# A change to a kernel

A Trainium2 kernel in raw Bass. Each change is traced through the code before it is run; then its result is given, and at the end why.

## The inputs

From the reference program:

~~~python
D_MODEL = 1024
BATCH = 1
SEQ = 256
DEPTH = 2
N_MIXERS = 2
CONV_WIDTH = 3
ATTN_GROUPS = ((128, 1), (512, 4), (2048, 16))
N_GROUPS = len(ATTN_GROUPS)
HEADS_PER_GROUP = 5
HEAD_DIM = 64
ATTN_WIDTH = N_GROUPS * HEADS_PER_GROUP * HEAD_DIM
ROPE_THETA = 10000.0
D_FF = 2816
N_EXPERTS = 8
TOP_K = 2
D_FF_EXPERT = 2816
RMS_EPS = 1e-6
N_EVEN = (DEPTH + 1) // 2
N_ODD = DEPTH // 2
GRID_W = 64
NA_HEADS = 4
SW_HEADS = 6
SW_KV_HEADS = 2
AX_HEADS = 6
AX_KV_HEADS = 2
MIX_WIDTH = (NA_HEADS + SW_HEADS + AX_HEADS) * HEAD_DIM
NA_WIN_ROWS = 8
NA_WIN_COLS = 16
SW_RADIUS = 128
BLOCK = 128
T5_BUCKETS = 32
T5_MAX_DIST = 128
FFN_HIDDEN = ((8 * D_MODEL + 3 * 256 - 1) // (3 * 256)) * 256
IN_SPLITS = (NA_HEADS * HEAD_DIM, NA_HEADS * HEAD_DIM, NA_HEADS * HEAD_DIM,
             SW_HEADS * HEAD_DIM, SW_KV_HEADS * HEAD_DIM, SW_KV_HEADS * HEAD_DIM,
             AX_HEADS * HEAD_DIM, AX_KV_HEADS * HEAD_DIM, AX_KV_HEADS * HEAD_DIM)
IN_WIDTH = sum(IN_SPLITS)
def setup_inputs(seed=0):
    out = dict(first_inputs(seed))
    for name, value in second_inputs(seed + 1).items():
        if name != "x":
            out[name + "_2"] = value
    return out
def setup_inputs(seed=0):
    import zlib
    import numpy as np
    out = dict(_drawn_inputs(seed))
    spreads = {}
    factors = {'g_attn_2': 8.0,
     'rpb_na_2': 5.952,
     'sink_sw_2': 8.0,
     't5_table_2': 7.857,
     'gq_ax_2': 8.0,
     'gk_ax_2': 8.0,
     'g_group_2': 8.0,
     'g_ffn_2': 8.0,
     'g_final_2': 5.45}
    for name, (base, spread) in spreads.items():
        noise = np.random.default_rng([zlib.crc32(name.encode()), seed]).standard_normal(out[name].shape)
        drawn = base * np.exp(spread * noise) if base else spread * noise
        out[name] = __import__('jax').numpy.asarray(drawn.astype(out[name].dtype))
    for name, factor in factors.items():
        out[name] = (out[name] * factor).astype(out[name].dtype)
    return out
~~~

## The kernel

This version passes the check below. Parts that the changes do not touch are left out, as marked.

~~~python
import math
from contextlib import ExitStack
import concourse.bass as bass
import numpy as np
from concourse import mybir
F32 = mybir.dt.float32
F32R = mybir.dt.float32r
I32 = mybir.dt.int32
U32 = mybir.dt.uint32
ALU = mybir.AluOpType
ACT = mybir.ActivationFunctionType
AXX = mybir.AxisListType.X
P = 128
S = 256
T = S // P
D = 1024
DC = D // P
F = 2816
FW = 256
STEPS = F // FW
# ... lines 21 to 25 left out
H1 = 15
HG = 5
W1 = H1 * HD
QKV1 = 3 * W1
QKV2 = 2048
H2 = 16
# ... lines 32 to 43 left out
MOD_W = 1024
MOD_SLOTS = 4
MOD_COLS, MOD_GATE = 2 * DC, DC
N_CONV_IN, N_CONV_OUT = 0, 24
N_FFN0 = 32
N_QKV1 = N_FFN0 + FFN_UNITS
N_WO1 = N_QKV1 + 24
N_MOE = N_WO1 + W1 // KR
assert N_MOE % R == 0 and N_MOE % H == 0 and FFN_UNITS % R == 0 and FFN_UNITS % H == 0
N_IN2, N_WO2, N_FFN2 = 0, 16, 24
LAYER_UNITS = N_FFN2 + FFN_UNITS
V_NORM, V_C, V_CONV, V_GA, V_GF, V_GG, V_ROWS = 0, 32, 48, 72, 88, 104, 120
C_ID, C_ONE, C_LT, C_IO, C_I8, C_FREQ, C_COS, C_SIN = 0, 128, 256, 384, 512, 520, 552, 616
C_W = 680
def ffn_order():
    order = []
    for j in range(STEPS + 2):
        if j < STEPS:
            order += [("gu", j, u) for u in range(4)]
        if j >= 2:
            order += [("down", j - 2, u) for u in range(FK)]
    return order
ORDER = ffn_order()
POS = {key: k for k, key in enumerate(ORDER)}
def mod_order():
    order = []
    for m in range(8):
        order += [(m, False, k, third) for k in range(DC) for third in range(2)]
        order += [(m, True, k, 2) for k in range(DC)]
    return order
MOD_ORDER = mod_order()
MOD_IN_CONV = MOD_GATE + MOD_COLS
# ... lines 76 to 81 stand in the diff
ROWS_NORMED = 20
HEAD_ORDER = (10, 1, 0, 11, 12, 3, 2, 13, 14, 5, 4, 15, 6, 7, 8, 9)
BIASED = [h for h in HEAD_ORDER if h < 10]
def spread(total, count, k):
    return (k + 1) * total // count - k * total // count if k < count else 0
def constants():
    c = np.zeros((P, C_W), np.float32)
    c[:, C_ID:C_ID + P] = np.eye(P)
    c[:, C_ONE:C_ONE + P] = 1.0
    c[:, C_LT:C_LT + P] = np.triu(np.ones((P, P)), 1)
    c[:, C_IO:C_IO + P] = np.arange(P)
    c[:, C_I8:C_I8 + E] = np.arange(E)
    c[:, C_FREQ:C_FREQ + 32] = np.float32(10000.0) ** (-np.arange(0, HD, 2, dtype=np.float32) / HD)
    freq = np.float32(10000.0) ** (-np.arange(0, 32, 2, dtype=np.float32) / 32)
    t = np.arange(S)
    ang = np.stack([(t // GW).astype(np.float32)[:, None] * freq, (t % GW).astype(np.float32)[:, None] * freq], 1)
    for at, f in ((C_COS, np.cos), (C_SIN, np.sin)):
        c[:, at:at + 64] = f(ang).astype(np.float32).reshape(T, P, 32).transpose(1, 0, 2).reshape(P, 64)
    q, k = np.arange(S)[:, None], np.arange(S)[None, :]
    masks = [(k <= q) & (q - k <= 128), (k <= q) & ((q - k) % 4 == 0), (k <= q) & ((q - k) % 16 == 0)]
    qc, kc = q % GW, k % GW
    start = np.clip(qc - 8, 0, GW - 16)
    masks.append((kc >= start) & (kc < start + 16))
    m = np.where(np.stack(masks), 0.0, NEG).astype(np.float32)
    m = np.ascontiguousarray(m.reshape(4, T, P, S).transpose(2, 0, 1, 3))
    rel = (S - 1) - np.arange(REL)
    n = np.abs(rel)
    nf = np.maximum(n, 8).astype(np.float32)
    large = 8 + (np.log(nf / np.float32(8)) / np.float32(math.log(16)) * 8).astype(np.int32)
    bucket = (rel > 0) * 16 + np.where(n < 8, n, np.minimum(large, 15))
    hot = np.zeros((33, REL), np.float32)
    hot[bucket, np.arange(REL)] = 8.0
# ... lines 114 to 119 left out
def build(nc, g, out, ctx):
    def sb(name, shape, dt=F32):
        return ctx.enter_context(nc.sbuf_tensor(name, shape, dt))
    def sem(name):
        return ctx.enter_context(nc.semaphore(name))
# ... lines 125 to 130 left out
    silu_c = sb("silu_c", [P, 16])
# ... lines 132 to 136 left out
    mod_ab = sb("mod_ab", [P, 2, 2, DC])
    mod_acc = sb("mod_acc", [P, 3 * D])
    mod_in = sb("mod_in", [P, MOD_SLOTS, MOD_W])
# ... lines 140 to 145 left out
    xstat = sb("head_stats", [P, 3, T, H2])
    ale = sb("head_weights", [P, T, H2])
# ... lines 148 to 152 left out
    rwf = sb("router_in", [P, DC, E])
    rwh = sb("router_high", [P, DC, E], F32R)
    rwl = sb("router_low", [P, DC, E], F32R)
# ... lines 156 to 175 left out
    hf = ex("hT_whole", [P, DC, S])
    rank = ex("ranks", [P, T, 2 * E + 1])
    gts = ex("gates", [P, T, 2 * E])
    now = ex("rank_gate_now", [P, 2, T])
    rt = ex("router_tmp", [P, 16, T, E])
    ridx = ex("router_idx", [P, T, E], U32)
    experts.close()
    mixers_again = ExitStack()
    mixers_again.enter_context(nc.sbuf_tensor("mixer_region", [P, T * QKV1 + 16 * S + 3 * T * S + 2 * T * S + 8 * P], F32))
    ctx.enter_context(mixers_again)
    ps = ctx.enter_context(nc.psum_tensor("ps", [P, 8, 512], F32))
    ident = table[:, C_ID:C_ID + P]
    ones = table[:, C_ONE:C_ONE + P]
    scratch = nc.dram_tensor("t5_by_distance", (6, REL), F32).ap()
    rpb_rev = nc.dram_tensor("rpb_reversed", (2 * 4 * 15, 31), F32).ap()
    class Flow:
        def __init__(self, k):
            self.raw_in = [sem(f"raw_in{k}_{i}") for i in range(R)]
            self.hi = sem(f"unit_high{k}")
            self.lo = sem(f"unit_split{k}")
            self.used = sem(f"unit_used{k}")
            self.silu = sem(f"silu_done{k}")
            self.act = sem(f"act_done{k}")
            self.tr = sem(f"actT_in_psum{k}")
            self.ath = sem(f"actT_high{k}")
            self.atl = sem(f"actT_split{k}")
    fa, fb = Flow("A"), Flow("B")
    s_table, s_x, s_pos, s_hotb, s_t5 = sem("table_in"), sem("x_in"), sem("pos_in"), sem("buckets_in"), sem("t5_in")
    s_vec = [sem(f"vec_in{i}") for i in range(7)]
    s_small = [sem(f"small_in{i}") for i in range(4)]
    s_vz, s_vt, s_cols, s_sc = sem("vecs_zeroed"), sem("vecsT_in_psum"), sem("cols_ready"), sem("silu_c_ready")
    s_bz = sem("t5_in_psum")
    s_rpi, s_rpr, s_bs, s_bw = sem("rpb_in"), sem("rpb_turned"), sem("t5_in_sbuf"), sem("t5_in_dram")
    s_az, s_bias = sem("mod_cols_zeroed"), sem("mod_cols_bias_in")
    s_gz, s_gbias = sem("mod_gate_zeroed"), sem("mod_gate_bias_in")
# ... lines 211 to 216 stand in the diff
    s_part, s_res = sem("proj_part_in_psum"), sem("residual_rows_added")
    s_sq, s_rstd, s_xna = sem("squares_summed"), sem("rstd_ready"), sem("xn_scalar_half")
    s_haf = sem("hT_whole_out")
    s_cva, s_cvd, s_cy, s_cyT = sem("conv_bc_out"), sem("conv_v_out"), sem("conv_w2_term"), sem("conv_done")
    s_qa, s_qd, s_q = sem("qkv_tile0_out"), sem("qkv_tile1_out"), sem("qkv_ready")
    s_qtp, s_qte = sem("qkT_in_psum"), sem("qkT_out")
    s_sc_ps, s_max, s_exp = sem("scores_in_psum"), sem("max_ready"), sem("exp_done")
    s_ptp, s_pte, s_pv = sem("probT_in_psum"), sem("probT_out"), sem("pv_in_psum")
    s_y, s_yTp, s_yTh, s_yTl = sem("y_ready"), sem("yT_in_psum"), sem("yT_high"), sem("yT_split")
    s_mask = sem("masks_in")
    s_bin = [sem("bias_in0"), sem("bias_in1")]
    s_al, s_ale = sem("lse_ready"), sem("lse_exp_done")
    s_rot = sem("rope_angles"), sem("rope_tables")
    s_fg, s_fgu = sem("final_gain_in"), sem("final_gain_used")
    s_now = sem("rank_gate_copied")
    s_rw, s_rwh, s_rws = sem("router_in_s"), sem("router_high_s"), sem("router_split_s")
    s_hb, s_hbe = sem("h_back_in_psum"), sem("h_tokens_ready")
    s_lg, s_le, s_lex, s_msk, s_rk, s_flag = (sem(n) for n in (
        "logits_in_psum", "top2_gap", "top2_exp", "route_masks", "ranks_in_psum", "passes_ready"))
    s_hot, s_gat, s_xeh, s_xel = sem("gather_hot_ready"), sem("gathered"), sem("xe_high"), sem("xe_split")
    s_hTp, s_hTe = sem("hotT_in_psum"), sem("hotT_out")
    s_yh, s_yl, s_scat, s_macc = sem("y_high_done"), sem("y_split"), sem("scattered"), sem("moe_added")
    s_mz = sem("moe_zeroed")
    s_fin, s_store = sem("rows_finished"), sem("stored")
    kp = lambda w: w.rearrange("(k p) n -> p k n", p=P)
    def blocks_source(w, width):
        v = kp(w)
        return lambda n: (v[:, 2 * (n % 4):2 * (n % 4) + 2, (n // 4) * width:(n // 4 + 1) * width], 2, width)
    def rows_source(w, rows=P):
        v = w.rearrange("(k p) n -> p k n", p=rows)
        return lambda n: (v[:, n, :], 1, D)
    def issue_unit(eng, f, n0, k, it, src, rows=P, moe_end=0):
# ... lines 249 to 321 left out
    def norm_gain(m):
        at = V_NORM + 8 * m if m < 4 else (V_GA, V_GF)[(m - 4) % 2] + 8 * ((m - 4) // 2)
        return cols[:, at:at + DC]
    def split_ahead(j):
        if j <= STEPS:
            at = POS["gu", j, 3] + 1 if j < STEPS else POS["down", STEPS - 2, 0]
            return min(at + LEAD, FFN_UNITS)
# ... lines 329 to 335 left out
    def _(sp):
        sp.dma_start(table[:, :], g["c_table"]).then_inc(s_table, 16)
        mod_at, gain_gone = [0], []
        def mods(n):
            for q in range(mod_at[0], mod_at[0] + n):
                m, _, k, third = MOD_ORDER[q]
                w = mod_source(m)[0]
                if q >= MOD_SLOTS:
                    sp.wait_ge(s_mused, q - MOD_SLOTS + 1)
                if q >= MOD_BEFORE_SECOND and q % MOD_SLOTS == 0 and not gain_gone:
                    sp.wait_ge(s_fgu, 1)
                    gain_gone.append(q)
                sp.dma_start(mod_in[:, q % MOD_SLOTS, :], w[k * P:(k + 1) * P, third * MOD_W:(third + 1) * MOD_W])\
                    .then_inc(s_min[q % MOD_SLOTS], 16)
            mod_at[0] += n
        def phase(f, n0, count, src, it=0, rows=P, between=0, moe_end=0):
            for k in range(count):
                issue_unit(sp, f, n0, k, it, src(k), rows, moe_end)
                mods(spread(between, min(count, MOD_OVER_FFN), k))
# ... lines 355 to 361 left out
        mods(MOD_COLS)
        phase(fa, N_CONV_IN, 24, blocks(g["conv_w_in"][0], 512), between=MOD_IN_CONV)
        phase(fa, N_CONV_OUT, 8, rows_of(g["conv_w_out"][0]))
        phase(fa, N_FFN0, FFN_UNITS, ffn_source(g["ffn_w_gate"][0], g["ffn_w_up"][0], g["ffn_w_down"][0]),
              between=MOD_GATE + MOD_COLS)
        phase(fa, N_QKV1, 24, blocks(g["attn_w_qkv"][0], 480), between=MOD_GATE + MOD_COLS)
        phase(fa, N_WO1, W1 // KR, rows_of(g["attn_w_o"][0], KR), rows=KR)
        mods(MOD_GATE + MOD_COLS)
# ... lines 370 to 379 left out
        with sp.If(more > 0):
            with sp.Fori(E, 2 * E) as it:
                experts_pass(it, it - E)
        with sp.Else():
            sp.nop()
        sp.wait_ge(s_mused, MOD_BEFORE_SECOND)
        sp.dma_start(mod_in[:, 0, :], g["final_g"].partition_broadcast(P)).then_inc(s_fg, 16)
        for l in range(2):
            n0 = l * LAYER_UNITS
            phase(fb, n0 + N_IN2, 16, lambda k: blocks(g["w_in_2"][l], 512)(4 * ORDER_IN2[k // 4] + k % 4),
                  between=MOD_GATE, moe_end=N_MOE + E * FFN_UNITS + E * FFN_UNITS * more)
            phase(fb, n0 + N_WO2, 8, rows_of(g["w_o_2"][l]))
            mods(MOD_COLS)
            phase(fb, n0 + N_FFN2, FFN_UNITS,
                  ffn_source(g["w_gu_2"][l][:, 0:F], g["w_gu_2"][l][:, F:2 * F], g["w_down_2"][l]),
                  between=MOD_GATE + (MOD_COLS if l == 0 else 0))
        sp.wait_ge(s_mused, len(MOD_ORDER))
        sp.dma_start(mod_in[:, 0, :], g["g_final_2"].partition_broadcast(P)).then_inc(s_fg, 16)
        for t in range(T):
            sp.wait_ge(s_fin, t + 1)
            sp.dma_start(out.rearrange("b (t p) d -> p (b t) d", p=P)[:, t, :], x[:, t, :]).then_inc(s_store, 16)
        sp.wait_ge(s_store, 16 * T)
    @block.gpsimd
    def _(pool):
        pool.memset(vecs, 0.0).then_inc(s_vz, 1)
        pool.wait_ge(s_vz, 1)
        rows = [(V_NORM, 32, g["norm_g"].rearrange("a b (k p) -> (a b k) p", p=P)),
                (V_C, 8, g["c"].rearrange("a (k p) -> (a k) p", p=P)),
                (V_C + 8, 8, g["c_2"].rearrange("a (k p) -> (a k) p", p=P)),
                (V_CONV, 24, g["conv_w"].rearrange("a i (k p) -> (a i k) p", p=P)),
                (V_GA, 16, g["g_attn_2"].rearrange("a (k p) -> (a k) p", p=P)),
                (V_GF, 16, g["g_ffn_2"].rearrange("a (k p) -> (a k) p", p=P)),
# ... lines 412 to 417 stand in the diff
                pool.wait_ge(s_mred, m)
# ... lines 419 to 424 stand in the diff
            pool.wait_ge(s_gz, m + 1)
            pool.dma_start(mod_acc[0:1, 2 * D:3 * D], bias[:, 2 * D:3 * D]).then_inc(s_gbias, 16)
            if m == 0:
                pool.dma_start(gains[:, :, 0, :], g["gq_ax_2"].partition_broadcast(P)).then_inc(s_small[0], 16)
                pool.dma_start(gains[:, :, 1, :], g["gk_ax_2"].partition_broadcast(P)).then_inc(s_small[1], 16)
                pool.dma_start(sinks[:, :, :], g["sink_sw_2"].partition_broadcast(P)).then_inc(s_small[2], 16)
    def mods_done(m, gate):
        return m * (MOD_COLS + MOD_GATE) + MOD_COLS + (MOD_GATE if gate else 0)
    HT = lambda s: 8 * s
    def head_list(second):
        heads = []
        if not second:
            for h in range(H1):
                heads.append((h // 2, h % 2, 8 + h // 2, h % 2, 2 * W1 + h * HD))
            return heads
        for h in range(4):
            heads.append((h // 2, h % 2, 2 + h // 2, h % 2, 512 + h * HD))
        for grp, (c0, v0) in enumerate(((4, 1280), (8, 1920))):
            for h in range(6):
                kv = h // 3
                same = kv == h % 2
                heads.append((c0 + h // 2, h % 2, c0 + 3 if same else 12 + grp, h % 2, v0 + kv * HD))
        return heads
    def key_tiles(second, qt):
        return T if second or qt else 1
    def head_order(second):
        return HEAD_ORDER if second else tuple(range(H1))
    HEADS_BEFORE = [0, H1, H1 + H2]
    YT0 = [0, 5, 9]
    TRANS = [16, 14, 14]
    TRANS_BEFORE = [0, 8, 15]
    @block.tensor
    def _(pe):
# ... lines 458 to 466 left out
        def sum_cols(m):
            pe.wait_ge(s_mused, mods_done(m, False))
            if m == 0:
                pe.wait_ge(s_cols, 1)
            for c in range(2 * DC):
                last = pe.matmul(ps[:, 7, c:c + 1], mod_acc[:, c * P:(c + 1) * P], ones[:, 0:1], start=True, stop=True)
            last.then_inc(s_mred, 1)
        def sum_gate(m):
            pe.wait_ge(s_mused, mods_done(m, True))
            for half in range(2):
                at = 2 * D + half * 512
                last = pe.matmul(ps[:, 4 + half, :], ones, mod_acc[:, at:at + 512], start=True, stop=True)
            last.then_inc(s_gred, 1)
        def normed_T(s):
            if s:
                pe.wait_ge(s_mga, s)
            for t, banks in ((0, (0, 1)), (1, (0, 1)), (0, (2,)), (1, (2,)), (0, (3,)), (1, (3,))):
                for b in banks:
# ... lines 485 to 490 left out
                    for c in (b, b + 4):
                        at = (c // 4) * S + t * P
                        last = pe.transpose(ps[:, 4 + b, at:at + P], xn[:, t, c * P:(c + 1) * P], ident)
                    if t == 1:
                        last.then_inc(s_htp, 1)
        def conv_in():
            for n in range(24):
# ... lines 498 to 505 left out
                for ci in range(4):
                    bank = 2 * (nb % 2) + ci // 2
                    dst = ps[:, bank, (ci % 2) * S:(ci % 2 + 1) * S]
                    for kk in range(2):
# ... lines 510 to 512 left out
                        last = product(pe, dst, wh, wl, hTh[:, k, :], hTl[:, k, :],
                                       start=(k == 0 and ci % 2 == 0), stop=k == DC - 1, skip_group_check=True)
# ... lines 515 to 539 left out
        def project_in(f, n0, nblocks, width, s, q0):
            for b in range(nblocks):
# ... lines 542 to 544 left out
                for kpair in range(4):
                    n = n0 + 4 * b + kpair
                    pe.wait_ge(f.lo, n + 1)
                    for t in range(T):
                        for kk in range(2):
# ... lines 550 to 552 left out
                            last = product(pe, ps[:, 2 * (b % 2) + t, 0:width],
# ... lines 554 to 556 left out
                                           start=k == 0, stop=k == DC - 1)
                    last.then_inc(f.used, 1)
        def qk_transposes(a):
# ... lines 560 to 564 left out
            for pair in range(TRANS[a] // 2):
# ... lines 566 to 568 left out
                for i in range(2):
                    c = 2 * pair + i
                    for t in range(T):
                        at = i * S + t * P
                        dst = ps[:, 4 + pair % 4, at:at + P]
# ... lines 574 to 587 left out
        def attention(a):
# ... lines 589 to 595 left out
            for p in range(pairs + 2):
# ... lines 597 to 607 left out
                for j in pair(p - 1):
# ... lines 609 to 611 left out
                    for qt in range(T):
                        for kt in range(key_tiles(second, qt)):
                            at = (qt * key_tiles(second, 0) + kt) * P
                            last = pe.transpose(ps[:, 6 + j % 2, at:at + P],
# ... lines 616 to 629 left out
        def y_transposes(a):
            w = KR if a == 0 else P
            chunks = W1 // KR if a == 0 else DC
            pe.wait_ge(s_y, a + 1)
            for pair in range(chunks // 2):
                if pair >= 4:
                    pe.wait_ge(s_yTl, 2 * YT0[a] + 2)
                for i in range(2):
                    c = 2 * pair + i
                    for t in range(T):
                        at = i * S + t * P
                        last = pe.transpose(ps[0:w, 4 + pair % 4, at:at + P], xn[:, t, c * w:(c + 1) * w], ident)
                last.then_inc(s_yTp, 1)
        def swiglu(f, n0, step0, tiles, it=0, first=(), hooks=None, gate=None):
            units, steps = FFN_UNITS * it, STEPS * it
            for j in range(STEPS + 2):
                if j < STEPS:
                    if j == 0:
                        for sm, v in first:
# ... lines 649 to 651 left out
                    for u in range(4):
                        n = n0 + POS["gu", j, u]
                        pe.wait_ge(f.lo, n + 1 + units)
                        for t in range(tiles):
                            for kk in range(2):
# ... lines 657 to 659 left out
                                last = product(pe, ps[:, gu_bank(j, tiles) + t, :],
# ... lines 661 to 663 left out
                                               start=k == 0, stop=k == DC - 1)
# ... lines 665 to 667 left out
                if 1 <= j <= STEPS:
# ... lines 669 to 672 left out
                    for t in range(tiles):
                        for kk in range(FK):
                            at = kk * S + t * P
                            last = pe.transpose(ps[:, 6, at:at + P], act[:, t, kk * P:(kk + 1) * P], ident)
# ... lines 677 to 679 left out
                if j == STEPS and gate is not None:
                    sum_gate(gate)
# ... lines 682 to 708 left out
            if gate in (1, 5):
                sum_cols(gate + 1)
# ... lines 711 to 716 left out
        project_out(fa, N_CONV_OUT, DC, P, lambda k: (s_cyT, 1))
        normed_T(1)
        first_ht = HT(1)
        swiglu(fa, N_FFN0, 0, T, gate=1)
# ... lines 721 to 731 left out
        for t in range(T):
            for c in range(DC):
# ... lines 734 to 737 left out
        for t in range(T):
            for c in range(DC):
                last = product(pe, ps[:, 7, t * E:(t + 1) * E], hTh[:, c, t * P:(t + 1) * P],
                               hTl[:, c, t * P:(t + 1) * P], rwh[:, c, :], rwl[:, c, :],
                               start=c == 0, stop=c == DC - 1)
# ... lines 743 to 752 left out
        def gather(value):
            pe.wait_ge(s_hot, value)
            for c in range(DC):
# ... lines 756 to 773 left out
        def expert(it):
# ... lines 775 to 782 left out
            swiglu(fa, N_MOE, STEPS, 1, it, first=[(s_xel, it + 1), (fa.act, STEPS + STEPS * it)],
# ... lines 784 to 798 left out
        for l in range(2):
# ... lines 800 to 813 left out
            project_out(fb, n0 + N_WO2, DC, P, lambda k: (s_yTl, 2 * YT0[1 + l] + k + 1))
            normed_T(s + 1)
            first_ht = HT(s + 1)
            swiglu(fb, n0 + N_FFN2, l * STEPS, T, gate=s + 1)
    @block.scalar
    def _(ac):
# ... lines 820 to 830 left out
        ac.activation(silu_c[:, :], cols[:, V_C:V_C + 16], ACT.Silu).then_inc(s_sc, 1)
# ... lines 832 to 843 left out
        def hT_high(s):
            ac.wait_ge(s_mcol, s + 1)
            for c in range(DC):
# ... lines 847 to 887 left out
        def attention(a, f, n_out, rows=P):
# ... lines 889 to 891 left out
            for p in range((n + 1) // 2):
                pair = range(2 * p, min(2 * p + 2, n))
                for i in pair:
# ... lines 895 to 901 left out
                    if second and h < 10 and BIASED.index(h) + 2 < 10:
                        bias_load(a, BIASED.index(h) + 2)
# ... lines 904 to 934 left out
        def yT_high(a):
            w = KR if a == 0 else P
            chunks = W1 // KR if a == 0 else DC
# ... lines 938 to 969 left out
        ac.activation(hTh[:, 0:DC, :].rearrange("p a b -> p (a b)"), cT, ACT.Copy).then_inc(s_cy, 1)
# ... lines 971 to 1002 left out
        ac.activation(ale[:, :, 0:H1], ale[:, :, 0:H1], ACT.Exp, scale=0.125).then_inc(s_ale, 1)
# ... lines 1004 to 1015 left out
        def xe_high(v):
            ac.wait_ge(s_gat, v)
            ac.activation(hTh[:, 0:DC, 0:P], ps[:, 2:4, :].rearrange("p a (c s) -> p (a c) s", c=4), ACT.Copy)\
# ... lines 1019 to 1088 left out
    def _(ve):
# ... lines 1090 to 1094 left out
        def rsqrt(v, y, b, done=None):
            link(ve.tensor_scalar(b.bitcast(I32), v.bitcast(I32), 1, None, ALU.arith_shift_right))
            link(ve.tensor_scalar(y.bitcast(I32), b.bitcast(I32), -1.0, float(0x5F3759DF), ALU.mult, ALU.add))
            for i in range(3):
                link(ve.scalar_tensor_tensor(out=b, in0=y, scalar=-0.5, in1=v, op0=ALU.mult, op1=ALU.mult))
                link(ve.tensor_tensor(b, b, y, ALU.mult))
                last = ve.scalar_tensor_tensor(out=y, in0=b, scalar=1.5, in1=y, op0=ALU.add, op1=ALU.mult)
                if i < 2 or done is None:
                    link(last)
                else:
                    last.then_inc(done[0], 1)
                    ve.wait_ge(*done)
        ve.memset(qkT[32:33, 0, 0:6], 1.0)
        ve.wait_ge(s_vt, 1)
        ve.tensor_copy(cols[:, :], ps[:, 7, 0:V_ROWS]).then_inc(s_cols, 1)
        ve.wait_ge(s_rpi, 16)
        ve.tensor_copy(qkv[0:120, 640:671], qkv[0:120, 600:631][:, ::-1]).then_inc(s_rpr, 1)
        ve.wait_ge(s_pos, 16)
        ve.wait_ge(s_table, 16)
        link(ve.tensor_copy(small[:, 98:100], small[:, 96:98].bitcast(I32)))
        sin_a, cos_a = rope_ang[:, 1, :, :], rope_ang[:, 0, :, :]
        for t in range(T):
            link(ve.tensor_scalar(cos_a[:, t, :], table[:, C_FREQ:C_FREQ + 32], small[:, 98 + t:99 + t], None, ALU.mult))
        link(ve.tensor_scalar(rope_k[:, :, :], cos_a, 1.0 / (2 * math.pi), 12582912.0, ALU.mult, ALU.add))
        link(ve.tensor_scalar(rope_k[:, :, :], rope_k[:, :, :], -12582912.0, None, ALU.add))
        c1 = 6.28125
        c2 = float(np.float32(2 * math.pi - c1).view(np.int32) & ~0xFFF)
        c2 = float(np.int32(c2).view(np.float32))
        c3 = 2 * math.pi - c1 - c2
        link(ve.scalar_tensor_tensor(out=sin_a, in0=rope_k[:, :, :], scalar=-c1, in1=cos_a, op0=ALU.mult, op1=ALU.add))
        link(ve.scalar_tensor_tensor(out=sin_a, in0=rope_k[:, :, :], scalar=-c2, in1=sin_a, op0=ALU.mult, op1=ALU.add))
        link(ve.scalar_tensor_tensor(out=sin_a, in0=rope_k[:, :, :], scalar=-c3, in1=sin_a, op0=ALU.mult, op1=ALU.add))
        link(ve.tensor_scalar(cos_a, sin_a, math.pi / 2, None, ALU.add))
        link(ve.tensor_scalar(rope_k[:, :, :], cos_a, math.pi, -2 * math.pi, ALU.is_gt, ALU.mult))
        link(ve.tensor_tensor(cos_a, cos_a, rope_k[:, :, :], ALU.add))
        ve.tensor_scalar(rope_ang[:, :, :, :], rope_ang[:, :, :, :], 3.1415925, -3.1415925, ALU.min, ALU.max)\
# ... lines 1131 to 1138 stand in the diff
                    ve.wait_ge(s_gbias, 16 * (m + 1))
                ve.wait_ge(s_min[q % MOD_SLOTS], 16 * (q // MOD_SLOTS + 1))
                if k >= 1:
                    ve.wait_ge(s_mused, q if gate else q - 1)
                acc = mod_acc[:, third * MOD_W:(third + 1) * MOD_W]
                at = k if m < 4 else DC + k
                ve.scalar_tensor_tensor(out=acc, in0=mod_in[:, q % MOD_SLOTS, :], scalar=silu_c[:, at:at + 1],
                                        in1=acc, op0=ALU.mult, op1=ALU.add).then_inc(s_mused, 1)
            mod_at[0] += n
        def mod_cols(m):
            ve.wait_ge(s_mred, m + 1)
            ve.scalar_tensor_tensor(out=mod_ab[:, m % 2, 0, :], in0=ps[:, 7, DC:2 * DC], scalar=1.0,
                                    in1=norm_gain(m), op0=ALU.add, op1=ALU.mult)
            ve.tensor_copy(mod_ab[:, m % 2, 1, :], ps[:, 7, 0:DC]).then_inc(s_mcol, 1)
        def residual(s, f=None, end=None):
            ve.wait_ge(s_mga, s + 1)
            before = ROWS_DONE[s] - PARTS
            for part in range(PARTS):
                t, half = part // 2, part % 2
                cut = slice(half * 512, (half + 1) * 512)
                src = macc[:, t, cut]
                if f is not None:
                    if part < PARTS - 1:
                        ve.wait_ge(s_part, (PARTS - 1) * PSUM_RESIDUALS.index(s) + part + 1)
                    else:
                        ve.wait_ge(f.used, end)
                    src = ps[:, part, :]
                link(ve.tensor_tensor(xn[:, t, cut], src, gate_bc[:, cut], ALU.mult))
                ve.tensor_tensor(x[:, t, cut], x[:, t, cut], xn[:, t, cut], ALU.add).then_inc(s_res, 1)
            ve.wait_ge(s_res, before + PARTS)
        def summed_rstd(before, done=None):
            ve.wait_ge(s_sq, before + PARTS)
            link(ve.scalar_tensor_tensor(out=small[:, 0:2], in0=small[:, 100:102], scalar=EPS, in1=small[:, 102:104],
                                         op0=ALU.add, op1=ALU.add))
            rsqrt(small[:, 0:2], small[:, 2:4], small[:, 4:6], done)
        def token_rstd(done):
            for t in range(T):
                ve.tensor_tensor_reduce(out=xn[:, t, :], in0=x[:, t, :], in1=x[:, t, :], scale=1.0, scalar=0.0,
                                        op0=ALU.mult, op1=ALU.add, accum_out=small[:, t:t + 1]).then_inc(dch, 1)
            chain[0] += T
            ve.wait_ge(dch, chain[0])
            link(ve.tensor_scalar(small[:, 0:2], small[:, 0:2], 1.0 / D, EPS, ALU.mult, ALU.add))
            rsqrt(small[:, 0:2], small[:, 2:4], small[:, 4:6], done)
        def norm(s, before=None):
# ... lines 1183 to 1188 left out
        def hT_low(s, whole=None, after=None):
            for c in range(DC):
# ... lines 1191 to 1194 left out
                ve.tensor_scalar(dst, ps[:, 4 + c % 4, (c // 4) * S:(c // 4 + 1) * S],
                                 mod_ab[:, s % 2, 0, c:c + 1], mod_ab[:, s % 2, 1, c:c + 1],
                                 ALU.mult, ALU.add).then_inc(s_haf, 1)
# ... lines 1198 to 1201 left out
            ve.wait_ge(s_htl, 8 * s + DC)
# ... lines 1203 to 1207 left out
        def swiglu(f, n0, step0, tiles, it=0, skip=0, hooks=None, between=0, opening=None):
            k = 0
            for j in range(STEPS + 2):
                while k < split_ahead(j):
# ... lines 1212 to 1215 left out
                    mods(spread(between, MOD_OVER_FFN, k))
# ... lines 1217 to 1232 left out
        def rotate(view_a, view_b, cs, sn, shape):
# ... lines 1234 to 1243 left out
            ve.tensor_tensor(view_b, tmp[2], tmp[3], ALU.add).then_inc(dch, 1)
            chain[0] += 2
            ve.wait_ge(dch, chain[0])
        def rope_first(part):
            for t in range(T):
                v = qkv[:, t * QKV1 + part * W1:t * QKV1 + (part + 1) * W1].rearrange("p (h a b) -> p h a b", h=H1, a=2)
                cs = rope_cs[:, 0, t, :][:, None, :].broadcast_to((P, H1, 32))
                sn = rope_cs[:, 1, t, :][:, None, :].broadcast_to((P, H1, 32))
                rotate(v[:, :, 0, :], v[:, :, 1, :], cs, sn, (P, H1, 32))
        BIN = [[0], [0]]
        def attention(a, extra=lambda i: None):
# ... lines 1255 to 1258 left out
            for i in range(n + 1):
                if i < n:
                    h = order[i]
                    slot = BIASED.index(h) % 2 if second and h < 10 else 0
                    if second and h < 10:
                        BIN[slot][0] += 64 if h < 4 else 32
                        ve.wait_ge(s_bin[slot], BIN[slot][0])
                        if h < 4:
                            link(ve.scalar_tensor_tensor(
# ... lines 1268 to 1270 left out
                                op0=ALU.mult, op1=ALU.add))
# ... lines 1272 to 1274 left out
                    for qt in range(T):
# ... lines 1276 to 1284 left out
                        ve.tensor_tensor_reduce(out=prob[:, i % 2, qt, 0:nk], in0=ps[:, 4 + i % 2, qt * S:qt * S + nk],
                                                in1=bias, scale=1.0, scalar=-3e38, op0=ALU.add, op1=ALU.max,
# ... lines 1287 to 1297 left out
        def yT_low(a):
            w = KR if a == 0 else P
            chunks = W1 // KR if a == 0 else DC
# ... lines 1301 to 1311 left out
        ve.wait_ge(s_sc, 1)
        mods(MOD_COLS)
# ... lines 1314 to 1321 left out
        mods(sum(spread(MOD_IN_CONV, 24, i) for i in range(AHEAD)))
        cT = qkv[:, 2048:4096].rearrange("p (c s) -> p c s", c=DC)
        bT = qkv[:, 0:2048].rearrange("p (c s) -> p c s", c=DC)
        vT = qkT[:, :, :].rearrange("p a b -> p (a b)")[:, 0:DC * (S + 2)].rearrange("p (c s) -> p c s", c=DC)
        ve.wait_ge(s_bw, 32)
        link(ve.memset(vT[:, :, 0:2], 0.0))
        def conv_chunks(c0):
            for tap in (2, 1, 0):
                for c in range(c0, c0 + 4):
# ... lines 1331 to 1333 left out
                    else:
                        ins = ve.scalar_tensor_tensor(out=cT[:, c, :], in0=vT[:, c, tap:tap + S], scalar=w,
                                                      in1=cT[:, c, :], op0=ALU.mult, op1=ALU.add)
# ... lines 1337 to 1341 left out
        for nb in range(6):
            while k < min(4 * (nb + 1) + LEAD, 24):
                split_low(ve, fa, N_CONV_IN + k)
                mods(spread(MOD_IN_CONV, 24, k))
# ... lines 1346 to 1361 left out
        ve.tensor_tensor(hTl[:, 0:DC, :], cT, hTh[:, 0:DC, :].bitcast(F32), ALU.subtract).then_inc(s_cyT, 1)
        lows(fa, N_CONV_OUT, AHEAD, 8)
        mod_cols(1)
        lows(fa, N_FFN0, 0, 3)
        residual(0, fa, N_FFN0)
        norm(1, 0)
        hT_low(1, after=last_two(fa, N_FFN0))
        swiglu(fa, N_FFN0, 0, T, skip=AHEAD, between=MOD_GATE + MOD_COLS)
        lows(fa, N_QKV1, 0, 3, P, 960)
        residual(1, fa, N_QKV1)
        norm(2, ROWS_DONE[0])
        mod_cols(2)
        hT_low(2, after=last_two(fa, N_QKV1, 960))
        mods(sum(spread(MOD_GATE + MOD_COLS, 24, i) for i in range(AHEAD)))
        ve.wait_ge(s_rot[1], 1)
        k = AHEAD
        for b in range(6):
            while k < min(4 * (b + 1) + LEAD, 24):
                split_low(ve, fa, N_QKV1 + k, 0, P, 960)
                mods(spread(MOD_GATE + MOD_COLS, 24, k))
                k += 1
            ve.wait_ge(fa.used, N_QKV1 + 4 * b + 4)
            ve.tensor_copy(qkv[:, QKV1 + b * 480:QKV1 + (b + 1) * 480], ps[:, 2 * (b % 2) + 1, 0:480])\
                .then_inc(s_qd, 1)
            if b in (1, 3):
                ve.wait_ge(s_qa, b + 1)
                ve.wait_ge(s_qd, b + 1)
                rope_first(b // 2)
        ve.wait_ge(s_qa, 6)
        ve.wait_ge(s_qd, 6)
        link(ve.memset(small[:, 8:9], 0.0))
        ve.memset(small[:, 9:10], 0.0).then_inc(s_q, 1)
# ... lines 1394 to 1400 stand in the diff
        mxs = xstat[:, 2, :, 0:H1].rearrange("p t (g h) -> p t g h", g=3)
        al = ale[:, :, 0:H1].rearrange("p t (g h) -> p t g h", g=3)
        sm = xstat[:, 1, :, 0:H1].rearrange("p t (g h) -> p t g h", g=3)
        top = small[:, 16:16 + T * HG].rearrange("p (t h) -> p t h", t=T)
        den = small[:, 32:32 + T * HG].rearrange("p (t h) -> p t h", t=T)
        tmp = small[:, 48:48 + T * HG].rearrange("p (t h) -> p t h", t=T)
        link(ve.tensor_tensor(top, mxs[:, :, 0, :], mxs[:, :, 1, :], ALU.max))
        link(ve.tensor_tensor(top, top, mxs[:, :, 2, :], ALU.max))
        for grp in range(3):
            last = ve.tensor_tensor(al[:, :, grp, :], mxs[:, :, grp, :], top, ALU.subtract)
        last.then_inc(s_al, 1)
        ve.wait_ge(s_ale, 1)
        link(ve.tensor_tensor(den, al[:, :, 0, :], sm[:, :, 0, :], ALU.mult))
        for grp in (1, 2):
            link(ve.tensor_tensor(tmp, al[:, :, grp, :], sm[:, :, grp, :], ALU.mult))
            link(ve.tensor_tensor(den, den, tmp, ALU.add))
        link(ve.reciprocal(den, den))
        for grp in range(3):
            ve.tensor_tensor(al[:, :, grp, :], al[:, :, grp, :], den, ALU.mult).then_inc(dch, 1)
        chain[0] += 3
        ve.wait_ge(dch, chain[0])
        def heads_out(n):
            for t in range(T):
                for b in range(2):
                    h0, h1 = 8 * b, min(8 * b + 8, n)
                    last = ve.tensor_tensor(
                        xn[:, t, h0 * HD:h1 * HD].rearrange("p (h d) -> p h d", d=HD),
                        ps[:, 2 * t + b, 0:(h1 - h0) * HD].rearrange("p (h d) -> p h d", d=HD),
                        ale[:, t, h0:h1][:, :, None].broadcast_to((P, h1 - h0, HD)), ALU.mult)
            return last
        heads_out(H1).then_inc(s_y, 1)
# ... lines 1432 to 1449 left out
        ve.tensor_tensor(rt[:, 0, :, :], rt[:, 4, :, :], rt[:, 7, :, :], ALU.add).then_inc(s_msk, 1)
        ve.memset(rt[:, 8, 0, 0:1], 0.0).then_inc(s_le, 1)
        ve.wait_ge(s_lex, 1)
        link(ve.tensor_scalar(rt[:, 9, :, 0:1], rt[:, 6, :, 0:1], 1.0, None, ALU.add))
        link(ve.reciprocal(rt[:, 9, :, 0:1], rt[:, 9, :, 0:1]))
        link(ve.tensor_tensor(rt[:, 10, :, 0:1], rt[:, 9, :, 0:1], rt[:, 6, :, 0:1], ALU.mult))
        for t in range(T):
            link(ve.tensor_scalar(rt[:, 11, t, :], rt[:, 4, t, :], rt[:, 9, t, 0:1], None, ALU.mult))
            for at in (0, E):
                link(ve.scalar_tensor_tensor(out=gts[:, t, at:at + E], in0=rt[:, 7, t, :], scalar=rt[:, 10, t, 0:1],
                                             in1=rt[:, 11, t, :], op0=ALU.mult, op1=ALU.add))
        ve.wait_ge(s_rk, 1)
        link(ve.scalar_tensor_tensor(out=rank[:, :, 0:E], in0=ps[:, 6, 0:T * E].rearrange("p (t e) -> p t e", t=T),
                                     scalar=1000.0, in1=rt[:, 0, :, :], op0=ALU.add, op1=ALU.mult))
        link(ve.tensor_scalar(rank[:, :, 0:E], rank[:, :, 0:E], -1000.0, None, ALU.add))
        link(ve.tensor_scalar(rank[:, :, E:2 * E], rank[:, :, 0:E], -float(P), None, ALU.add))
# ... lines 1466 to 1471 left out
        def xe_low(v):
            ve.wait_ge(s_xeh, v)
            ve.tensor_tensor(hTl[:, 0:DC, 0:P], ps[:, 2:4, :].rearrange("p a (c s) -> p (a c) s", c=4),
                             hTh[:, 0:DC, 0:P].bitcast(F32), ALU.subtract).then_inc(s_xel, 1)
        def add_scattered(t, value):
            ve.wait_ge(s_scat, value)
            ve.scalar_tensor_tensor(out=macc[:, t, :], in0=ps[:, 2:4, :].rearrange("p a b -> p (a b)"),
                                    scalar=now[:, 1, t:t + 1], in1=macc[:, t, :], op0=ALU.mult, op1=ALU.add)\
# ... lines 1480 to 1518 left out
        for part in range(PARTS):
            t, cut = part // 2, slice(part % 2 * 512, (part % 2 + 1) * 512)
            ve.scalar_tensor_tensor(out=x[:, t, cut], in0=x[:, t, cut], scalar=small[:, 2 + t:3 + t],
                                    in1=mod_in[:, 0, cut], op0=ALU.mult, op1=ALU.mult).then_inc(s_res, 1)
        ve.wait_ge(s_res, ROWS_NORMED)
        ve.memset(small[:, 105:106], 0.0).then_inc(s_fgu, 1)
        for l in range(2):
# ... lines 1526 to 1536 left out
            mods(sum(spread(MOD_GATE, 16, i) for i in range(AHEAD)))
# ... lines 1538 to 1542 left out
            def axial_norm_and_rope():
# ... lines 1544 to 1550 left out
                link(ve.tensor_scalar(ssx[:, 0, :], ssx[:, 0, :], 1.0 / HD, EPS, ALU.mult, ALU.add))
                rsqrt(ssx[:, 0, :], ssx[:, 1, :], ssx[:, 2, :])
                ve.wait_ge(s_small[0], 16)
                ve.wait_ge(s_small[1], 16)
                for t in range(T):
                    link(ve.tensor_tensor(ax(t), ax(t), ssx[:, 1, 8 * t:8 * t + 8][:, :, None].broadcast_to((P, 8, HD)), ALU.mult))
                    for kind, h0, h1 in ((0, 0, 6), (1, 6, 8)):
                        link(ve.tensor_tensor(ax(t)[:, h0:h1, :], ax(t)[:, h0:h1, :],
                                              gains[:, l, kind, :][:, None, :].broadcast_to((P, h1 - h0, HD)), ALU.mult))
                    v = qkv[:, t * QKV2 + 1408:t * QKV2 + 1920].rearrange("p (h x a b) -> p h x a b", x=2, a=2, b=16)
                    cs = table[:, C_COS + 32 * t:C_COS + 32 * t + 32].rearrange("p (x b) -> p x b", x=2)
                    sn = table[:, C_SIN + 32 * t:C_SIN + 32 * t + 32].rearrange("p (x b) -> p x b", x=2)
                    rotate(v[:, :, :, 0, :], v[:, :, :, 1, :], cs[:, None, :, :].broadcast_to((P, 8, 2, 16)),
                           sn[:, None, :, :].broadcast_to((P, 8, 2, 16)), (P, 8, 2, 16))
            k = AHEAD
            for b in range(4):
                while k < min(4 * (b + 1) + LEAD, 16):
                    split_low(ve, fb, n0 + N_IN2 + k)
                    mods(spread(MOD_GATE, 16, k))
                    k += 1
                ve.wait_ge(fb.used, n0 + N_IN2 + 4 * b + 4)
                c = ORDER_IN2[b]
                ve.tensor_copy(qkv[:, QKV2 + c * 512:QKV2 + (c + 1) * 512], ps[:, 2 * (b % 2) + 1, :]).then_inc(s_qd, 1)
                if b == 1:
                    axial_norm_and_rope()
            ve.wait_ge(s_qa, q0 + 4)
            ve.wait_ge(s_qd, q0 + 4)
            for grp, c in ((0, 1152), (1, 1792)):
                for t in range(T):
                    at = 2 * QKV2 + (grp * T + t) * P
                    for i in range(2):
                        last = ve.tensor_copy(qkv[:, at + i * HD:at + (i + 1) * HD],
                                              qkv[:, t * QKV2 + c + (1 - i) * HD:t * QKV2 + c + (2 - i) * HD])
# ... lines 1584 to 1590 stand in the diff
            for t in range(T):
                last = ve.tensor_scalar(ale[:, t, 0:6], xstat[:, 2, t, 4:10], -1.0, None, ALU.mult)
                link(last)
                last = ve.tensor_tensor(ale[:, t, 0:6], ale[:, t, 0:6], small[:, 20:26], ALU.add)
            last.then_inc(s_al, 1)
            ve.wait_ge(s_ale, 2 + l)
            link(ve.tensor_tensor(xstat[:, 1, :, 4:10], xstat[:, 1, :, 4:10], ale[:, :, 0:6], ALU.add))
            link(ve.reciprocal(ale[:, :, :], xstat[:, 1, :, :]))
            link(heads_out(H2))
            groups = ((0, 256), (256, 640), (640, 1024))
            for i, (c0, c1) in enumerate(groups):
                for t in range(T):
                    link(ve.tensor_tensor_reduce(out=qkT[:, 0:4, :].rearrange("p a b -> p (a b)")[:, 0:c1 - c0],
                                                 in0=xn[:, t, c0:c1], in1=xn[:, t, c0:c1], scale=1.0, scalar=0.0,
                                                 op0=ALU.mult, op1=ALU.add, accum_out=ssx[:, 0, 2 * i + t:2 * i + t + 1]))
                link(ve.tensor_scalar(ssx[:, 0, 2 * i:2 * i + 2], ssx[:, 0, 2 * i:2 * i + 2], 1.0 / (c1 - c0), EPS,
                                      ALU.mult, ALU.add))
            rsqrt(ssx[:, 0, 0:6], ssx[:, 1, 0:6], ssx[:, 2, 0:6])
            mod_cols(s + 1)
            for i, (c0, c1) in enumerate(groups):
                for t in range(T):
                    last = ve.tensor_scalar(xn[:, t, c0:c1], xn[:, t, c0:c1], ssx[:, 1, 2 * i + t:2 * i + t + 1], None,
                                            ALU.mult)
            last.then_inc(s_y, 1)
            yT_low(1 + l)
            lows(fb, n0 + N_WO2, AHEAD, 8)
            lows(fb, n0 + N_FFN2, 0, 3)
            residual(s, fb, n0 + N_FFN2)
            norm(s + 1, ROWS_NORMED if l == 0 else ROWS_DONE[5])
            hT_low(s + 1, after=last_two(fb, n0 + N_FFN2))
            swiglu(fb, n0 + N_FFN2, l * STEPS, T, skip=AHEAD, between=MOD_GATE + (MOD_COLS if l == 0 else 0))
            if l == 0:
# ... lines 1623 to 1626 left out
        for t in range(T):
            ve.scalar_tensor_tensor(out=x[:, t, :], in0=x[:, t, :], scalar=small[:, 2 + t:3 + t],
                                    in1=mod_in[:, 0, :], op0=ALU.mult, op1=ALU.mult).then_inc(s_fin, 1)
# ... lines 1630 to 1648 left out
~~~

## The check

Each version is built for the chip and then run in the instruction-level simulator with its race detector on. The run must end, and the outputs must be finite and agree with the reference within bounds. A version can fail by a data race, a semaphore race, a deadlock, NaN or inf, wrong values, a read of memory that it has not written, or a refusal by the build. The simulator fills memory that was never written with NaN and refuses most reads of bytes that still belong to an earlier tile. The race detector takes semaphore waits and drains, with what follows from them, as order. Queue order serves between TensorE's matmuls and transposes, except in the row-tile case below; on another engine it does not order a compute instruction's write after an earlier compute instruction's read, whatever the distance. It also counts as data races, when nothing orders them, two engines on one PSUM bank and 32-partition quadrant, reads included; two matmuls from different row tiles of one tiling mode into one bank and quadrant; and two Pool instructions in which different Q7 cores both read or both write the same 16 partitions, the cores being counted from each operand's start partition. A wait on an engine's compute instruction covers its earlier compute instructions. Most reads of SBUF or PSUM bytes last written under another tensor's name are refused, padding included.

## Change 1, to the kernel above

~~~diff
--- before.py
+++ after.py
@@ -76,6 +76,8 @@
 MOD_OVER_FFN = 4 + (STEPS - 1) * STEP_UNITS - 2 * FK
 MOD_BEFORE_SECOND = 5 * MOD_COLS + 4 * MOD_GATE
 ORDER_IN2 = (2, 3, 0, 1)
+POOL_MODS = [(3 * MOD_COLS + 3 * MOD_GATE, MOD_GATE + MOD_COLS), (5 * MOD_COLS + 5 * MOD_GATE, MOD_COLS),
+             (7 * MOD_COLS + 7 * MOD_GATE, MOD_COLS)]
 PARTS = 4
 PSUM_RESIDUALS = (0, 1, 2, 4, 5, 6, 7)
 ROWS_DONE = [4, 8, 12, 16, 24, 28, 32, 36]
@@ -211,6 +213,7 @@
     s_min = [sem(f"mod_in{i}") for i in range(MOD_SLOTS)]
     s_mused, s_mred, s_gred = sem("mod_unit_used"), sem("mod_cols_in_psum"), sem("mod_gate_in_psum")
     s_mga, s_mcol = sem("mod_gate_ready"), sem("mod_cols_ready")
+    s_mterm = sem("mod_term_scaled")
     dch = sem("vector_chain")
     ach = sem("scalar_chain")
     s_xn, s_htp, s_hth, s_htl = sem("xn_ready"), sem("hT_in_psum"), sem("hT_high_done"), sem("hT_split")
@@ -412,6 +415,25 @@
                 (V_GG, 16, g["g_group_2"].rearrange("a (k p) -> (a k) p", p=P))]
         for i, (at, n, src) in enumerate(rows):
             pool.dma_start(vecs[at:at + n, :], src).then_inc(s_vec[i], 16)
+        terms = [0]
+        def mods(first, count):
+            pool.wait_ge(s_sc, 1)
+            for q in range(first, first + count):
+                m, gate, k, third = MOD_ORDER[q]
+                if not gate and (k, third) == (0, 0):
+                    pool.wait_ge(s_bias, 16 * (m + 1))
+                if gate and k == 0:
+                    pool.wait_ge(s_gbias, 16 * (m + 1))
+                pool.wait_ge(s_min[q % MOD_SLOTS], 16 * (q // MOD_SLOTS + 1))
+                if k >= 1 or q == first:
+                    pool.wait_ge(s_mused, q if gate or q == first else q - 1)
+                acc = mod_acc[:, third * MOD_W:(third + 1) * MOD_W]
+                at = k if m < 4 else DC + k
+                term = mod_in[:, q % MOD_SLOTS, :]
+                pool.tensor_scalar(term, term, silu_c[:, at:at + 1], None, ALU.mult).then_inc(s_mterm, 1)
+                terms[0] += 1
+                pool.wait_ge(s_mterm, terms[0])
+                pool.tensor_tensor(acc, acc, term, ALU.add).then_inc(s_mused, 1)
         for m in range(8):
             bias = mod_source(m)[1]
             if m:
@@ -419,6 +441,8 @@
             pool.memset(mod_acc[:, 0:2 * D], 0.0).then_inc(s_az, 1)
             pool.wait_ge(s_az, m + 1)
             pool.dma_start(mod_acc[0:1, 0:2 * D], bias[:, 0:2 * D]).then_inc(s_bias, 16)
+            if m in (4, 5, 7):
+                mods(*POOL_MODS[(4, 5, 7).index(m)])
             if m:
                 pool.wait_ge(s_gred, m)
             pool.memset(mod_acc[:, 2 * D:3 * D], 0.0).then_inc(s_gz, 1)
@@ -1131,8 +1155,15 @@
             .then_inc(s_rot[0], 1)
         mod_at = [0]
         def mods(n):
+            skipped = 0
+            for first, count in POOL_MODS:
+                if mod_at[0] == first and n:
+                    mod_at[0] += count
+                    skipped = 1
             for q in range(mod_at[0], mod_at[0] + n):
                 m, gate, k, third = MOD_ORDER[q]
+                if skipped and q == mod_at[0]:
+                    ve.wait_ge(s_mused, q)
                 if not gate and (k, third) == (0, 0):
                     ve.wait_ge(s_bias, 16 * (m + 1))
                 if gate and k == 0:
@@ -1394,7 +1425,6 @@
         mod_cols(3)
         ve.wait_ge(s_mask, 16)
         def beside_heads(i):
-            mods(spread(MOD_GATE + MOD_COLS, H1 + 1, i))
             if 1 <= i <= AHEAD:
                 split_low(ve, fa, N_WO1 + i - 1, 0, KR)
         attention(0, beside_heads)
@@ -1584,7 +1614,6 @@
             last.then_inc(s_q, 1)
             ve.wait_ge(s_mask, 16 * (2 + l))
             def beside_heads(i):
-                mods(spread(MOD_COLS, H2 + 1, i))
                 if 1 <= i <= AHEAD:
                     split_low(ve, fb, n0 + N_WO2 + i - 1)
             attention(1 + l, beside_heads)
~~~

### Trace

1. The diff in order.
 - Constants: `POOL_MODS`, three (first, count) pairs into `MOD_ORDER`.
 - Semaphores: `s_mterm` is added.
 - Pool: a local `mods(first, count)` waits on `s_sc`, `s_bias`, `s_gbias`, `s_min`, `s_mused`; scales `mod_in` in place by `silu_c`; adds it to `mod_acc`; increments `s_mterm` and `s_mused`.
 - Pool loop: `mods` is called at m = 4, 5, 7, between the column bias DMA and the gate memset.
 - Vector `mods`: jumps `mod_at` over a pair when it equals `first`, then waits `s_mused >= q`.
 - Both `beside_heads`: the call to `mods` goes (24 units in attention 0, 16 in each later one).

2. The numbers. DC = 1024 / 128 = 8, so MOD_COLS = 16 and MOD_GATE = 8. Each m takes 24 entries of `MOD_ORDER`: 16 for columns, 8 for the gate. The pairs become (3*16 + 3*8, 24) = (72, 24), (5*16 + 5*8, 16) = (120, 16) and (7*16 + 7*8, 16) = (168, 16). They cover q 72..95, 120..135 and 168..183. In `MOD_ORDER`, 72..87 are the columns of m = 3, 88..95 the gate of m = 3, 120..135 the columns of m = 5, and 168..183 the columns of m = 7.

3. Which units did the removed calls perform? The loading side shows the sequence: `mods(MOD_COLS)` gives 0..15, the conv phase 24 gives 16..39, FFN0 gives 40..63, QKV1 gives 64..87, and `mods(MOD_GATE + MOD_COLS)` after WO1 gives 88..111. The constant MOD_BEFORE_SECOND = 5*16 + 4*8 = 112 agrees. Attention 0 in Vector therefore performed 88..111. The second half: IN2 of l = 0 gives 112..119, then 120..135 in attention 1, 136..159 in FFN2, 160..167 in IN2 of l = 1, and 168..183 in attention 2. The second and third pairs match the removed calls. The first does not: it starts at 72 where attention 0 started at 88.

4. Does a later count make up for it? Vector enters QKV1 with `mod_at` = 64. It first runs the sum over `range(AHEAD)`; AHEAD is defined in lines left out. `spread(24, 24, k)` is 1 for every k, so that call covers AHEAD units from 64 on. Each following `split_low` is followed by `mods(1)`, which takes unit 64 + k, leaving `mod_at` = 72 after k = 7. At k = 8, `mods(1)` finds `mod_at[0] == first` with 72 == 72 and n = 1, sets `mod_at` = 96, and marks `skipped`. The remaining 16 calls would take 96..111, ending at 112. The total agrees, so no later index would drift; the order in time is what differs.

5. Vector at k = 8: `if skipped and q == mod_at[0]: ve.wait_ge(s_mused, q)` is a wait for 96. Units 0..71 have each added one, so `s_mused` stands at 72. Another 24 increments must come from Pool, since after the change only Vector and Pool increment this semaphore in the printed lines, and Vector is parked.

6. When does Pool run units 72..95? The call is `mods(*POOL_MODS[(4, 5, 7).index(m)])` at m = 4. Before it, in the same pass of the loop, stands `pool.wait_ge(s_mred, m)`, which is `s_mred >= 4`. That wait protects the column accumulators from the memset for m = 4.

7. Who raises `s_mred` to 4? `sum_cols(m)` adds one per call, for m = 0, 1, 2, 3. The fourth, `sum_cols(3)`, opens with `pe.wait_ge(s_mused, mods_done(3, False))`. `mods_done(3, False)` = 3*24 + 16 = 88. With `s_mused` at 72 TensorE cannot pass it. The place of that call among TensorE's left-out lines does not matter: wherever it stands, it needs 88.

8. The cycle, then: Vector waits for `s_mused` 96; the increments 73..96 are in Pool's m = 4 block; Pool waits for `s_mred` 4; TensorE's `sum_cols(3)` waits for `s_mused` 88. Could Pool be inside an earlier call? At m = 3 it zeroes columns after `s_mred >= 3` (needs 64), issues the bias, waits `s_gred >= 3` (gate of m = 2, needs 72), zeroes the gate and issues that bias. All of this can complete at 72, and there is no `mods` call at m = 3. Pool then stops at m = 4. Nothing breaks the ring.

9. The loading queue cannot help. For q = 76 it executes `sp.wait_ge(s_mused, 73)`, so it stops after the load of q = 75. That queue also carries QKV1 weight units, so it falls behind too.

10. Could something fail sooner? Up to unit 71 Vector's own path is unchanged: `skipped` stays 0, so no new wait is made. Pool has executed no new compute instruction by then. `s_mterm` has not moved. No race candidate is reached.

11. The remaining places, briefly. Pool's `tensor_scalar` and `tensor_tensor` work on SBUF fp32, which GpSimd may access; the in-place scale waits on `s_min`, and the add waits on `s_mterm`. The Trainium skill page "GPSIMD Engine Reference" says consecutive Pool instructions do not synchronise its cores; here the semaphore waits stand between scale and add, and each core keeps to its own partitions. For q with k >= 1, columns wait `s_mused >= q - 1`, which covers the previous add on the same third two units back; gates wait for q. `silu_c` is covered by `s_sc`. These operands are legal, and none is reached before the stop.

12. Weighing: the only fault found is the first pair's start. It is certain on every schedule, since it is a ring of semaphore thresholds: 96 on Vector, 4 on Pool, 88 on TensorE, with the counter at 72. The forecast is that the run stops during the QKV1 projection, with these engines waiting on each other.

Verdict before the run: it deadlocks (chance of passing: 3 in 100).

### Result

The version deadlocked.

~~~text
DeadlockException: Deadlock detected!
simulate(): machine quiescent with 41 timeline(s) still parked — deadlock:
  core 0 I-10695: parked on SemWait { wait: SyncWait { sync_type: semaphore, id: 101, ant_name: Some("raw_inA_1"), wait_mode: sem_ge_imm, wait_value: Some(240), wait_reg: None }, receive_overhead_ns: 4 }
  core 0 I-13915: parked on SemWait { wait: SyncWait { sync_type: semaphore, id: 171, ant_name: Some("mod_unit_used"), wait_mode: sem_ge_imm, wait_value: Some(96), wait_reg: None }, receive_overhead_ns: 11 }
  core 0 I-2441: parked on SemWait { wait: SyncWait { sync_type: semaphore, id: 173, ant_name: Some("mod_gate_in_psum"), wait_mode: sem_ge_imm, wait_value: Some(3), wait_reg: None }, receive_overhead_ns: 35 }
  core 0 I-458: parked on SemWait { wait: SyncWait { sync_type: semaphore, id: 171, ant_name: Some("mod_unit_used"), wait_mode: sem_ge_imm, wait_value: Some(73), wait_reg: None }, receive_overhead_ns: 0 }
  core 0 I-4696: parked on SemWait { wait: SyncWait { sync_type: semaphore, id: 112, ant_name: Some("unit_splitA"), wait_mode: sem_ge_imm, wait_value: Some(108), wait_reg: None }, receive_overhead_ns: 29 }
[cut]
~~~

## Trying a fix

Steps 3 to 8 found this fault: `mod_unit_used` 96 is Vector's jump at `mod_at` 72. The cut message parks Pool earlier than step 8 says, at `mod_gate_in_psum` 3. The first pair must start at 88, 4 * 16 + 3 * 8; the other two already match the removed calls.

~~~diff
--- before.py
+++ after.py
@@ -77,5 +77,5 @@
 MOD_BEFORE_SECOND = 5 * MOD_COLS + 4 * MOD_GATE
 ORDER_IN2 = (2, 3, 0, 1)
-POOL_MODS = [(3 * MOD_COLS + 3 * MOD_GATE, MOD_GATE + MOD_COLS), (5 * MOD_COLS + 5 * MOD_GATE, MOD_COLS),
+POOL_MODS = [(4 * MOD_COLS + 3 * MOD_GATE, MOD_GATE + MOD_COLS), (5 * MOD_COLS + 5 * MOD_GATE, MOD_COLS),
              (7 * MOD_COLS + 7 * MOD_GATE, MOD_COLS)]
 PARTS = 4
~~~

Vector performs 64..87, so `sum_cols(3)` gets its 88 and Pool's m = 4 block can start. Pool adds the gate of m = 3 and the columns of m = 4; Vector jumps from 88 to 112 at its next nonzero call. The risk is a left-out PSUM access that relied on Vector's order through `s_mused`, or the Pool path, which has not run yet. The printed waits look sufficient, so a pass is likely. Chance of passing: 85 in 100.

The patched version passed the check.

The run confirms 88 as the first start; the patched version was not run on a chip. It cures the fault and keeps all three Pool groups and Vector's skips, and adds no wait. "The cut message parks Pool" at 3 is an inference: the message names no engine, and the printed `pool.wait_ge(s_gred, m)` at m = 3 fits. The other printed pairs need no mending. The left-out PSUM order named as a risk raised no report.

## Why change 1 failed

The rule comes from the code: a wait must be met by increments that do not depend on what stands behind it on the waiting engine. Before the change Vector added every unit itself, in index order, so its waits on the counter asked for nothing from Pool beyond the bias loads. A chip would hang as well (not run); the Trainium skill's hang page lists unsatisfiable semaphore waits as a cause.

The trace in hindsight. The forecast was right. Steps 4 and 5 decided it: the jump from 72 to 96 and the wait for 96, which the message prints. Step 9's wait for 73 is confirmed too.

Step 8 is false in "All of this can complete at 72": `mod_gate_in_psum` had not reached 3, so gate sum 2 had not run. Step 6 names a real later barrier, but where step 8 has "Pool then stops at m = 4", the stop was likely the gate wait of m = 3.

Step 12's "4 on Pool, 88 on TensorE" gives waits not reached; the printed ones are 3 and, on `unit_splitA`, 108, likely Pool's and TensorE's. Vector parks after the split of QKV1 unit k = 8, which is count 32 + 66 + 9 = 107, so split 108 stands behind its wait for 96, and the ring that fits the message closes there. The place of `sum_gate(2)` is in left-out lines.

To carry over. When work on a shared counter moves to another engine, recount the exact index where the old caller stood, and check that everything the new engine waits for before its first unit can happen with the counter at that index and the waiting engine held at its wait.
